# A change to a kernel

A Trainium2 kernel in raw Bass. Each change is traced through the code before it is run; then its result is given, and at the end why.

## The inputs

From the reference program:

~~~python
D_MODEL = 1024
BATCH = 1
SEQ = 512
DEPTH = 1
DEC_BATCH = 8
DEC_SEQ = 4
PAST_LEN = 4096
PAGE_SIZE = 128
D_CONV = D_MODEL
CONV_WIDTH = 31
CONV_BUF = CONV_WIDTH - 1
M_HEADS = 4
D_M = 2 * D_MODEL
DV = D_M // M_HEADS
DK = DV // 2
D_QK = M_HEADS * DK
D_FF = 4 * D_MODEL
CHUNK = 128
EPS = 1e-6
FGATE_BIAS_INIT = 3.0
IN_SIZES = (D_CONV, D_CONV, D_QK, D_QK, D_M, D_M, M_HEADS, M_HEADS, D_MODEL, D_MODEL)
D_IN = sum(IN_SIZES)
kernel_name = "conformer_mlstm_gated_hybrid_step"
_drawn_inputs = setup_inputs
def setup_inputs(seed: int = 0) -> dict:
    key = jax.random.key(seed)
    ks = jax.random.split(key, 32)
    nrm = jax.random.normal
    f32 = jnp.float32
    x_prompt = nrm(ks[0], (BATCH, SEQ, D_MODEL), f32)
    x_sample = nrm(ks[1], (DEC_BATCH, DEC_SEQ, D_MODEL), f32)
    state_conv = nrm(ks[2], (DEPTH, DEC_BATCH, CONV_BUF, D_CONV), f32)
    state_C = 0.1 * nrm(ks[3], (DEPTH, DEC_BATCH, M_HEADS, DV, DK), f32)
    state_n = 0.5 * nrm(ks[4], (DEPTH, DEC_BATCH, M_HEADS, DK), f32)
    state_m = nrm(ks[5], (DEPTH, DEC_BATCH, M_HEADS), f32)
    def gain(k, n):
        return 1.0 + 0.05 * nrm(k, (DEPTH, n), f32)
    f_start = sum(IN_SIZES[:7])
    b_in = 0.02 * nrm(ks[8], (DEPTH, D_IN), f32)
    b_in = b_in.at[:, f_start:f_start + M_HEADS].add(FGATE_BIAS_INIT)
    return {
        "x_prompt": x_prompt,
        "x_sample": x_sample,
        "state_conv": state_conv,
        "state_C": state_C,
        "state_n": state_n,
        "state_m": state_m,
        "g_pre_mix": gain(ks[6], D_MODEL),
        "w_in": nrm(ks[7], (DEPTH, D_MODEL, D_IN), f32) * D_MODEL ** -0.5,
        "b_in": b_in,
        "w_dw": nrm(ks[9], (DEPTH, CONV_WIDTH, D_CONV), f32) * CONV_WIDTH ** -0.5,
        "b_dw": 0.02 * nrm(ks[10], (DEPTH, D_CONV), f32),
        "g_cln": gain(ks[11], D_CONV),
        "b_cln": 0.02 * nrm(ks[12], (DEPTH, D_CONV), f32),
        "w_conv_out": nrm(ks[13], (DEPTH, D_CONV, D_MODEL), f32) * D_CONV ** -0.5,
        "g_mh": gain(ks[14], D_M),
        "w_m_out": nrm(ks[15], (DEPTH, D_M, D_MODEL), f32) * D_M ** -0.5,
        "w_o": nrm(ks[16], (DEPTH, D_MODEL, D_MODEL), f32) * D_MODEL ** -0.5,
        "g_post_mix": gain(ks[17], D_MODEL),
        "g_pre_ff": gain(ks[18], D_MODEL),
        "w_ff1": nrm(ks[19], (DEPTH, D_MODEL, D_FF), f32) * D_MODEL ** -0.5,
        "b_ff1": 0.02 * nrm(ks[20], (DEPTH, D_FF), f32),
        "w_ff2": nrm(ks[21], (DEPTH, D_FF, D_MODEL), f32) * D_FF ** -0.5,
        "b_ff2": 0.02 * nrm(ks[22], (DEPTH, D_MODEL), f32),
        "g_post_ff": gain(ks[23], D_MODEL),
    }
def setup_inputs(seed=0):
    import zlib
    import numpy as np
    out = dict(_drawn_inputs(seed))
    spreads = {}
    factors = {'b_cln': 5.042, 'b_ff1': 4.228, 'b_ff2': 6.01}
    for name, (base, spread) in spreads.items():
        noise = np.random.default_rng([zlib.crc32(name.encode()), seed]).standard_normal(out[name].shape)
        drawn = base * np.exp(spread * noise) if base else spread * noise
        out[name] = __import__('jax').numpy.asarray(drawn.astype(out[name].dtype))
    for name, factor in factors.items():
        out[name] = (out[name] * factor).astype(out[name].dtype)
    return out
~~~

## The kernel

This version passes the check below. Parts that the changes do not touch are left out, as marked.

~~~python
import math
import concourse.bass as bass
from concourse import mybir
from contextlib import ExitStack
P = 128
D_MODEL = 1024
KT = D_MODEL // P
SEQ = 512
DEC_B, DEC_T = 8, 4
NS = DEC_B * DEC_T
TT = SEQ + NS
FRONT = 256
BACK = TT - FRONT
PARTS = ((0, FRONT), (FRONT, TT))
EARLY = 288
LATE = TT - EARLY
ADDED = 6
LATE_TILES = ((0, 1), (1, 3), (3, 5), (5, 6), (6, 8))
WIDTH = 31
HIST = WIDTH - 1
SROW = HIST + DEC_T
UCOLS = HIST + SEQ + DEC_B * SROW
HEADS = 4
DV, DK = 512, 256
VT, QT = DV // P, DK // P
ST = SEQ // P
EPS = 1e-6
RING = 4
C_RING = 4
HID = 16
PERHEAD = 2 * QT + 2 * VT
C_GLU = 0
C_HEAD = C_GLU + 2 * KT
C_GATE = C_HEAD + HEADS * PERHEAD
C_CONV = C_GATE + 2 * KT
C_MEM = C_CONV + KT
C_OUT = C_MEM + 2 * KT
C_FF = C_OUT + KT
PERHALF = HID + 2 * KT
N_CHUNKS = C_FF + 2 * PERHALF
USES = ["q0", "q1", "k0", "k1", "v0", "kts", "v1", "v2", "v3", "v4",
        "o0", "cu0", "cu1", "o1", "cu2", "cu3", "o2", "o3",
        "pv0", "cu4", "cu5", "pv1", "cu6", "pv2", "cu7", "pv3"]
USES_HEAD = len(USES) // 2
BY_CHUNK = {"q0": 0, "q1": 1, "k0": 2, "k1": 3, "v4": 7, "o0": 8, "o1": 9, "o2": 10, "o3": 11}
BY_SLOT = [[n for n in USES[s::2] if n not in BY_CHUNK] for s in range(2)]
S_HEAD = KT
S_GATE = S_HEAD + HEADS * USES_HEAD
S_CONV = S_GATE + KT
S_MEM = S_CONV + KT // 2
S_OUT = S_MEM + KT // 2
S_FF = S_OUT + KT // 2
S_HALF = HID // 2 + KT // 2
COLS = {}
_at = 0
for _name, _n in (("b_ug", 8), ("b_ua", 8), ("b_q", 8), ("b_k", 8), ("b_o", 16), ("b_gc", 8), ("b_gm", 8),
                  ("b_dw", 8), ("g_cln", 8), ("b_cln", 8), ("g_pre_mix", 8), ("g_mh", 16), ("g_post_mix", 8),
                  ("g_pre_ff", 8), ("b_ff1", 32), ("b_ff2", 8), ("g_post_ff", 8)):
    COLS[_name] = _at
    _at += _n
N_COLS = _at
R_NEGM, R_M, R_WINTER, R_WK, R_DEC = 0, TT, 2 * TT, 2 * TT + NS, 2 * TT + 2 * NS
N_ROW = R_DEC + DEC_B
PT_AT = [0, 512, 896, 1152]
N_PT = 1280
ORDER = [0, 2, 4, 6, 1, 3, 5, 7]
QUAD = 4
APART = NS + NS // QUAD
ST_AT = [(0, 0), (1, 0), (2, 0), (1, 384), (2, 256)]
V_TAPS = [(5, 8), (8, 11), (11, 14)]
O_TAPS = [(14, 16), (16, 16), (16, 22), (22, 24)]
# ... lines 72 to 78 stand in the diff
        self.n, self.off = 0, 0
    def loop(self, i, per):
        self.start, self.per, self.off = self.n, per, i * per
    def leave(self, turns):
        assert self.n - self.start == self.per, (self.n - self.start, self.per)
        self.n, self.off = self.start + self.per * turns, 0
    def add(self):
        self.n += 1
        return self.off + self.n
def hybrid_layer(nc, xT, wstream, w_gates, cols, b_gates, b_v, w_dw, hist, c_in, n_in, m_in,
                 yT, conv_p, conv_s, c_p, n_p, m_p, c_s, n_s, m_s):
    f32, f32r = mybir.dt.float32, mybir.dt.float32r
    ALU = mybir.AluOpType
    ACT = mybir.ActivationFunctionType
    X = mybir.AxisListType.X
    rows_dram = nc.dram_tensor("head_rows", (HEADS, N_ROW), f32, kind="Internal").ap()
    ctx = ExitStack()
    with ctx:
        cursor = [4224]
        def at(name, shape, dt, where=None):
            size = 4
            for n in shape[1:]:
                size *= n
            size = (size + 31) // 32 * 32
            where_ = cursor[0] if where is None else where
            t = nc.alloc_sbuf_tensor_at(name, shape, dt, offset=where_)
            if where is None:
                cursor[0] += size
            assert max(cursor[0], where_ + size) <= 229344, (name, cursor[0])
            return t
        wraw = at("wraw", [P, 2, KT, P], f32)
        whi = at("whi", [P, RING, KT, P], f32r)
        wlo = at("wlo", [P, RING, KT, P], f32r)
        col = at("col", [P, N_COLS], f32)
        wdw = at("wdw", [P, KT, WIDTH], f32)
        ones = at("ones", [P, P], f32)
        ident = at("ident", [P, P], f32)
        causal = at("causal", [P, P], f32)
        causal_s = at("causal_s", [NS, DEC_B, DEC_T], f32)
        own = at("own", [NS, DEC_B], f32)
        nold = at("nold", [P, HEADS, QT, DEC_B], f32)
        nnew = at("nnew", [P, HEADS, QT, DEC_B], f32)
        npn = at("npn", [P, HEADS, QT], f32)
        eps = at("eps", [P, 1], f32)
        tiny = at("tiny", [P, 1], f32)
        ln_share = at("ln_share", [P, 1], f32)
        warm = at("warm", [P, 1], f32)
        acol = at("acol", [P, ST + 1, HEADS], f32)
        wkcol = at("wkcol", [NS, HEADS], f32)
        mcol = at("mcol", [P, HEADS], f32)
        sel = at("sel", [P, NS], f32)
        asmp = at("asmp", [P, KT, 2, NS], f32r, cursor[0])
        rst = at("rst", [P, TT], f32)
        xa0 = cursor[0]
# ... lines 133 to 151 left out
        vtok = at("vtok", [P, ST + 1, DV], f32)
        pt = at("pt", [P, N_PT], f32)
        kw = at("kw", [P, ST, DK], f32)
# ... lines 155 to 158 left out
        qT = at("qT", [P, QT, TT], f32)
        kT = at("kT", [P, QT, TT], f32)
        hb = at("hb", [P, N_ROW], f32)
        wkp = at("wkp", [P, ST], f32)
# ... lines 163 to 169 left out
        swin = at("swin", [P, DEC_B, DEC_T, WIDTH], f32, cursor[0] - 2 * SEQ * 4)
        sqacc = at("sqacc", [P, SEQ], f32)
        qm = at("qm", [P, QT, DEC_B * NS], f32)
        qn = at("qn", [P, QT, P], f32)
        pts = at("pts", [NS, P], f32)
        nd = at("nd", [P, QT, DEC_B], f32)
        kr = at("kr", [P, QT, DEC_B], f32)
# ... lines 177 to 179 left out
        cst = at("cst", [P, VT, DK], f32, cursor[0])
# ... lines 181 to 184 left out
        kn = at("kn", [P, QT, NS], f32, cursor[0])
        accs = at("accs", [P, 2, NS], f32)
        crg = at("crg", [P, C_RING, QT, DV], f32)
# ... lines 188 to 192 left out
        rout = at("rout", [HEADS, N_ROW], f32, rw)
        rw += N_ROW * 4
# ... lines 195 to 249 left out
        hsq_ready, hsum_ready, ss_ready, var_ready, std_ready = (sem(n) for n in (
            "hsq_ready", "hsum_ready", "ss_ready", "var_ready", "std_ready"))
        kl_ready, kst_ready = sem("kl_ready"), sem("kst_ready")
        np_used, nn_ready = sem("np_used"), sem("nn_ready")
# ... lines 254 to 285 left out
        def own_columns(ap):
            return bass.AP(ap.tensor, ap.offset, [ap.ap[0], [NS + DEC_T, DEC_B], [1, DEC_T]])
# ... lines 288 to 303 left out
        def _(sp):
# ... lines 305 to 317 left out
            sp.dma_start(nold[:, :, :, :], n_in).then_inc(const_in, 16)
# ... lines 319 to 343 left out
        def _(pool):
# ... lines 345 to 354 left out
            pool.memset(row["one"][:, SEQ:TT].rearrange("h (b t) -> h b t", t=DEC_T)[:, :, 0:1], 0.0).then_inc(one_ready, 1)
# ... lines 356 to 359 left out
            pool.affine_select(out=causal_s[:, :, :], in_=causal_s[:, :, :], compare_op=ALU.is_ge, fill=-1e30, base=0,
                               pattern=[[DEC_T, DEC_B], [1, DEC_T]], channel_multiplier=-1).then_inc(pool_step, 1)
            pool.wait_ge(pool_step, 12)
            pool.affine_select(out=causal_s[:, :, :], in_=causal_s[:, :, :], compare_op=ALU.is_ge, fill=-1e30, base=0,
                               pattern=[[-DEC_T, DEC_B], [0, DEC_T]], channel_multiplier=1).then_inc(pool_step, 1)
            pool.affine_select(out=own[:, :], in_=own[:, :], compare_op=ALU.is_ge, fill=0.0, base=0,
                               pattern=[[-DEC_T, DEC_B]], channel_multiplier=1).then_inc(pool_step, 1)
            pool.wait_ge(pool_step, 14)
            pool.affine_select(out=own[:, :], in_=own[:, :], compare_op=ALU.is_ge, fill=0.0, base=DEC_T - 1,
                               pattern=[[DEC_T, DEC_B]], channel_multiplier=-1).then_inc(pool_step, 1)
# ... lines 370 to 382 left out
            def pack(ct):
# ... lines 384 to 388 left out
                src = u[:, ct, HIST + SEQ:].rearrange("p (b r) -> p b r", r=SROW)[:, :, DEC_T:SROW]
# ... lines 390 to 400 left out
            def rows_load(h):
                pool.dma_start(hb[:, :], rows_dram[bass.ds(h, 1), :].broadcast_to([P, N_ROW])).then_inc(hb_in, 16)
            def bias_load(h):
                pool.dma_start(bv[:, :], b_v[bass.ds(h, 1), :].broadcast_to([P, DV])).then_inc(bv_in, 16)
# ... lines 405 to 447 left out
            pool.wait_ge(nn_ready, 2 * HEADS)
            pool.dma_start(n_s, nnew[:, :, :, :]).then_inc(small_saved, 16)
# ... lines 450 to 452 left out
        def _(act):
# ... lines 454 to 514 left out
            def gate_weights():
                act.wait_ge(rex_ready, 3)
                act.activation(rout[:, R_WINTER:N_ROW], rout[:, R_WINTER:N_ROW], ACT.Exp).then_inc(rex_done, 1)
# ... lines 518 to 546 left out
            for s in range(ST + 1):
                n = P if s < ST else NS
# ... lines 549 to 554 left out
            with act.Fori(0, HEADS) as h:
                def use(name):
                    return wait_filled(act, h, name)
# ... lines 558 to 564 left out
                act.activation(hb[:, R_M:R_M + SEQ], hb[:, R_M:R_M + SEQ], ACT.Exp, bias=ln_share[:, :], scale=-2.0).then_inc(expm_ready, 1)
                act.wait_ge(rowT_used, ST + 6)
                act.activation(wkp[:, :], acol[:, 0:ST, bass.ds(h, 1)].rearrange("p s a -> p (s a)"), ACT.Exp,
                               bias=hb[:, R_NEGM + SEQ - 1:R_NEGM + SEQ]).then_inc(wkp_ready, 1)
                for s in range(ST - 1):
                    act.activation(pt[:, PT_AT[s] + P:PT_AT[s] + SEQ - P * s], hb[:, R_NEGM + P * (s + 1):R_NEGM + SEQ],
                                   ACT.Exp, bias=acol[:, s, bass.ds(h, 1)]).then_inc(w_ready, 1)
                split(5)
                s = use("k0")
                act.activation(kT[:, 0:1, :], slot(s), ACT.Identity, bias=c("b_k", 2 * h)).then_inc(drained[s], 1)
                split(6)
                split(7)
                s = use("k1")
                act.activation(kT[:, 1:2, :], slot(s), ACT.Identity, bias=c("b_k", 2 * h + 1)).then_inc(drained[s], 1)
                act.wait_ge(w_diag, 5 * h + 5)
                apart(act)
                for s in range(ST):
# ... lines 582 to 584 left out
                act.activation(d, d, ACT.Exp, bias=acol[0:NS, ST, bass.ds(h, 1)]).then_inc(w_ready, 1)
                act.wait_ge(bv_in, 16 * h + 16)
                s = use("kts")
# ... lines 588 to 606 left out
                act.activation(vst[0:NS, :], vtok[0:NS, ST, :], ACT.Copy).then_inc(vs_hi, 1)
                act.activation(vst[64:96, :], vtok[0:NS, ST, :], ACT.Copy).then_inc(vs_all, 1)
# ... lines 609 to 612 left out
                for k in range(VT):
                    if k > 0:
                        split(11 + k)
                    s = use(f"o{k}")
# ... lines 617 to 619 left out
                    if k == 1:
                        act.wait_ge(sden_ready, h + 1)
                        act.activation(sst[:, 0:1], side[:, 2, 0:1], ACT.Abs).then_inc(sden_abs, 1)
                        act.activation(npn[:, bass.ds(h, 1), :], side[:, 2:3, P:P + QT], ACT.Copy).then_inc(np_used, 1)
                act.preload_act_table_set("natural_log_exp_and_others")
                def weighted_square(k):
                    s = use(f"pv{k}")
                    if k >= 2:
                        act.wait_ge(hsum_ready, VT * h + (k - 1))
                    act.activation(sqh[:, k % 2, :], psum[s][:, 0, :], ACT.Square).then_inc(hsq_ready, 1)
# ... lines 630 to 832 left out
        def _(dve):
            V = nc.vector
            st = Steps()
            def mark(ins):
                ins.then_inc(dve_step, 1)
                return st.add()
# ... lines 839 to 888 left out
            def up_gated(j):
# ... lines 890 to 894 left out
                V.scalar_tensor_tensor(new, fr[:, 1, SEQ:TT].rearrange("p (b t) -> p b t", t=DEC_T), c("b_ua", j),
                                       sg[:, SEQ:TT].rearrange("p (b t) -> p b t", t=DEC_T), ALU.add, ALU.mult).then_inc(u_full, 1)
# ... lines 897 to 916 left out
            def glu(i, after={}):
                for k in range(4):
                    lo(i, 4, k + 3)
                    if k % 2 == 1:
# ... lines 921 to 926 left out
                        V.scalar_tensor_tensor(new, across(psum[1][:, :, :], SEQ, TT).rearrange("p (b t) -> p b t", t=DEC_T),
                                               c("b_ua", j), sg[:, SEQ:TT].rearrange("p (b t) -> p b t", t=DEC_T),
# ... lines 929 to 931 left out
            seq = lambda name: row[name][:, SEQ:TT].rearrange("h (b t) -> h b t", t=DEC_T)
            def gate_logits():
# ... lines 934 to 936 left out
                n = mark(V.tensor_tensor(sqs[0:36, :], across(side[0:36, 0:2, :]), rst[0:36, :], ALU.mult))
                dve.wait_ge(dve_step, n)
                n = mark(V.tensor_scalar(row["fg"][:, :], sqs[32:36, :], bg[32:36, :], None, ALU.add))
                dve.wait_ge(dve_step, n)
                V.scalar_tensor_tensor(row["ex"][:, :], row["fg"][:, :], -1.0, row["fg"][:, :], ALU.mult, ALU.min).then_inc(fx_ready, 1)
                ig = mark(V.tensor_scalar(row["ig"][:, :], sqs[0:4, :], bg[0:4, :], None, ALU.add))
            def gate_decay():
                dve.wait_ge(ln_ready, 1)
                lf = mark(V.scalar_tensor_tensor(row["fg"][:, :], row["fg"][:, :], 0.0, row["ex"][:, :], ALU.min, ALU.subtract))
                dve.wait_ge(dve_step, lf)
                n = mark(V.tensor_tensor_scan(row["B"][:, :], row["one"][:, :], row["fg"][:, :], 0.0, ALU.mult, ALU.add))
                dve.wait_ge(dve_step, n)
            def gate_max():
                n = mark(V.tensor_tensor(row["a"][:, :], row["ig"][:, :], row["B"][:, :], ALU.subtract))
                dve.wait_ge(dve_step, n)
                mark(V.tensor_tensor_scan(row["M"][:, 0:SEQ], row["a"][:, 0:SEQ], row["a"][:, 0:SEQ], 0.0, ALU.max, ALU.max))
                n = mark(V.tensor_tensor(seq("M")[:, :, 0], seq("a")[:, :, 0], m0[:, :], ALU.max))
                for t in range(1, DEC_T):
                    dve.wait_ge(dve_step, n)
                    n = mark(V.tensor_tensor(seq("M")[:, :, t], seq("M")[:, :, t - 1], seq("a")[:, :, t], ALU.max))
                dve.wait_ge(dve_step, n)
            def gate_rows():
                mark(V.tensor_tensor(rout[:, R_M:R_M + TT], row["B"][:, :], row["M"][:, :], ALU.add))
                mark(V.tensor_scalar(rout[:, R_NEGM:R_NEGM + TT], row["M"][:, :], -1.0, None, ALU.mult))
                last = seq("M")[:, :, DEC_T - 1]
                V.tensor_tensor(rout[:, R_WINTER:R_WK].rearrange("h (b t) -> h b t", t=DEC_T),
                                m0[:, :].rearrange("h (b a) -> h b a", a=1).broadcast_to([HEADS, DEC_B, DEC_T]), seq("M"),
                                ALU.subtract).then_inc(rex_ready, 1)
                V.tensor_tensor(rout[:, R_WK:R_DEC].rearrange("h (b t) -> h b t", t=DEC_T), seq("a"),
                                seq("M")[:, :, DEC_T - 1:DEC_T].broadcast_to([HEADS, DEC_B, DEC_T]), ALU.subtract).then_inc(rex_ready, 1)
                V.tensor_tensor(rout[:, R_DEC:N_ROW], m0[:, :], last, ALU.subtract).then_inc(rex_ready, 1)
# ... lines 968 to 984 left out
            dve.wait_ge(rowT_used, ST + 6)
# ... lines 986 to 989 left out
            with dve.Fori(0, HEADS) as h:
                st.loop(h, DVE_PER_HEAD)
                hh = bass.ds(h, 1)
                def use(name):
                    return wait_filled(dve, h, name)
# ... lines 995 to 998 left out
                def taps(first, last):
                    for tap in range(first, last):
                        for q in range(2):
                            w = wdw[:, bass.ds(2 * h + q, 1), tap].rearrange("p a -> p (a)")
                            src = tile(u, 2 * h + q, tap, SEQ)
                            sum_ = accp[:, q:q + 1, :]
                            if tap == 0:
                                ins = V.tensor_scalar(sum_, src, w, c("b_dw", 2 * h + q), ALU.mult, ALU.add)
                            else:
                                if tap > first:
                                    dve.wait_ge(dve_step, conv_at[q])
                                elif q == 0:
                                    dve.wait_ge(dve_step, conv_at[1])
                                ins = V.scalar_tensor_tensor(sum_, src, w, sum_, ALU.mult, ALU.add)
                            if tap == WIDTH - 1:
                                ins.then_inc(conv_sum, 1)
                            else:
                                conv_at[q] = mark(ins)
                def sample_products(q):
                    rows = tile(u, 2 * h + q, HIST + SEQ, DEC_B * SROW)
                    windows = bass.AP(rows.tensor, rows.offset, [rows.ap[0], [SROW, DEC_B], [1, DEC_T], [1, WIDTH]])
                    w = wdw[:, bass.ds(2 * h + q, 1), :].rearrange("p (a b) w -> p a b w", a=1)
                    return mark(V.tensor_tensor(swin[:, :, :, :], windows, w.broadcast_to([P, DEC_B, DEC_T, WIDTH]), ALU.mult))
                def sample_sum(q, n):
                    dve.wait_ge(dve_step, n)
                    return mark(V.tensor_reduce(accs[:, q, :].rearrange("p (b t) -> p b t", t=DEC_T), swin[:, :, :, :], X, ALU.add))
                conv_at = [0] * 2
                split(3)
                s = use("q0")
                V.tensor_scalar(qT[:, 0:1, :], slot(s), c("b_q", 2 * h), DK ** -0.5, ALU.add, ALU.mult).then_inc(drained[s], 1)
                taps(0, 2)
                split(4)
                s = use("q1")
                V.tensor_scalar(qT[:, 1:2, :], slot(s), c("b_q", 2 * h + 1), DK ** -0.5, ALU.add, ALU.mult).then_inc(drained[s], 1)
                dve.wait_ge(hb_in, 16 * h + 16)
                for s in range(ST):
                    V.tensor_tensor(pt[:, PT_AT[s]:PT_AT[s] + P], hb[:, R_NEGM + P * s:R_NEGM + P * (s + 1)], causal[:, :],
                                    ALU.add).then_inc(w_diag, 1)
                V.tensor_tensor(spread(pts[:, :]), by_quad(hb[0:NS, R_NEGM + SEQ:R_NEGM + TT]),
                                by_quad(causal_s[:, :, :].rearrange("s b t -> s (b t)")), ALU.add).then_inc(w_diag, 1)
                was_drained("q0")
                was_drained("q1")
                qd = [own_columns(qm[:, kk, :]) for kk in range(QT)]
                for kk in range(QT):
                    V.tensor_tensor(qd[kk], qT[:, kk, SEQ:TT].rearrange("p (b t) -> p b t", t=DEC_T),
                                    hb[:, R_WINTER:R_WK].rearrange("p (b t) -> p b t", t=DEC_T), ALU.mult).then_inc(ops_ready, 1)
                split(5)
                dve.wait_ge(ops_ready, 5 * h + 2)
                for kk in range(QT):
                    old = nold[:, hh, kk, :].rearrange("p a (j i c) -> p (a j) i c", j=QUAD, c=1)
                    V.tensor_tensor(spread(qn[:, kk, :]).rearrange("p j (i t) -> p j i t", t=DEC_T),
                                    qd[kk].rearrange("p (j i) t -> p j i t", j=QUAD),
                                    old.broadcast_to([P, QUAD, DEC_B // QUAD, DEC_T]), ALU.mult).then_inc(ops_ready, 1)
                split(6)
# ... lines 1053 to 1069 stand in the diff
                    s = use(f"v{s_}")
                    V.tensor_tensor(vtok[:, s_, :], psum[s][:, 0, :], bv[:, :], ALU.add).then_inc(drained[s], 1)
                    if s_ == 0:
                        dve.wait_ge(kh_ready, h + 1)
                        V.tensor_tensor(kwl[:, :], kws[:, :], kwh[:, :].bitcast(f32), ALU.subtract).then_inc(kl_ready, 1)
                    if s_ >= 2:
                        if s_ == 3:
                            dve.wait_ge(dve_step, sums_at)
                        n = sample_products(s_ - 2)
                    if s_ == 1:
                        dve.wait_ge(kt_used, ST * h + ST)
                        n = mark(V.tensor_tensor(ksum[:, :], kw[:, 0, :], kw[:, 1, :], ALU.add))
                        dve.wait_ge(dve_step, n)
                        n = mark(V.tensor_tensor(ksum[:, :], ksum[:, :], kw[:, 2, :], ALU.add))
                        dve.wait_ge(dve_step, n)
                        V.tensor_tensor(ksum[:, :], ksum[:, :], kw[:, 3, :], ALU.add).then_inc(ksum_ready, 1)
                    if s_ == 3:
                        dve.wait_ge(pt_ready, 5 * h + 5)
                        w = mark(V.tensor_tensor(sqacc[:, P:SEQ], pt[:, P:SEQ], pt[:, PT_AT[1]:PT_AT[2]], ALU.add))
                        dve.wait_ge(dve_step, w)
                        w = mark(V.tensor_tensor(sqacc[:, 2 * P:SEQ], sqacc[:, 2 * P:SEQ], pt[:, PT_AT[2]:PT_AT[3]], ALU.add))
                        dve.wait_ge(dve_step, w)
                        V.tensor_tensor(sqacc[:, 3 * P:SEQ], sqacc[:, 3 * P:SEQ], pt[:, PT_AT[3]:N_PT], ALU.add).then_inc(wsum_ready, 1)
                    if s_ < 3:
                        taps(*V_TAPS[s_])
                    if s_ >= 2:
                        sums_at = sample_sum(s_ - 2, n)
                    if s_ == 2:
                        dve.wait_ge(st_ready, 5 * h + 5)
                        dve.wait_ge(w_ready, 8 * h + 2 * ST)
                        for q in range(ST + 1):
                            bank, at_ = ST_AT[q]
                            if q < ST:
                                w_ = SEQ - P * q
                                d = pt[:, PT_AT[q]:PT_AT[q] + w_]
                                V.tensor_tensor(d, d, side[:, bank, at_:at_ + w_], ALU.mult).then_inc(pt_ready, 1)
                            else:
                                d = spread(pts[:, :])
                                V.tensor_tensor(d, d, by_quad(side[0:NS, bank, at_:at_ + NS]), ALU.mult).then_inc(pt_ready, 1)
                split(8)
                s = use("v4")
                n = mark(V.tensor_tensor(vtok[0:NS, ST, :], psum[s][0:NS, 0, :], bv[0:NS, :], ALU.add))
                dve.wait_ge(dve_step, n)
                V.tensor_tensor(vtok[0:NS, ST, :], psum[s][NS:2 * NS, 0, :], vtok[0:NS, ST, :], ALU.add).then_inc(drained[s], 1)
                split(9)
                dve.wait_ge(vs_hi, h + 1)
                V.tensor_tensor(vst[NS:2 * NS, :], vtok[0:NS, ST, :], vst[0:NS, :].bitcast(f32), ALU.subtract).then_inc(ops_ready, 1)
                dve.wait_ge(den_squared, h + 1)
                V.scalar_tensor_tensor(sqacc[:, :], hb[:, R_M:R_M + SEQ], CAP, sqacc[:, :], ALU.min, ALU.max).then_inc(d_ready, 1)
                def update(n):
                    s = use(f"cu{n}")
                    b = ORDER[n]
                    V.scalar_tensor_tensor(crg[:, n % C_RING, :, :], crg[:, n % C_RING, :, :], hb[:, R_DEC + b:R_DEC + b + 1],
                                           psum[s][:, :, :], ALU.mult, ALU.add).then_inc(drained[s], 1)
                for k in range(VT):
                    if k == 0:
                        update(0)
                        split(10)
                        update(1)
                    if k == 1:
                        update(2)
                        update(3)
                    split(11 + k)
                    taps(*O_TAPS[k])
                    if k == 1:
                        dve.wait_ge(sden_abs, h + 1)
                        sd = mark(V.tensor_tensor(sst[:, 0:1], sst[:, 0:1], mcol[:, hh], ALU.max))
# ... lines 1137 to 1149 stand in the diff
                        dve.wait_ge(d_ready, h + 1)
                    V.tensor_tensor(sqacc[:, :], sqacc[:, :], sqh[:, k % 2, :], ALU.add).then_inc(hsum_ready, 1)
                    if k == VT - 1:
# ... lines 1153 to 1158 stand in the diff
                dve.wait_ge(hst_ready, h + 1)
                for k in range(VT):
                    d = tile(hm, 4 * h + k, SEQ, NS)
                    V.scalar_tensor_tensor(d, side[:, 3:4, NS * k:NS * (k + 1)], c("g_mh", 4 * h + k), d, ALU.mult,
                                           ALU.mult).then_inc(hst_used, 1)
                dve.wait_ge(std_ready, h + 1)
                was_drained("pv3")
                apart(dve)
                for k in range(VT):
                    d = tile(hm, 4 * h + k, 0, SEQ)
                    ins = V.scalar_tensor_tensor(d, d, c("g_mh", 4 * h + k), sqacc[:, :].rearrange("p (a t) -> p a t", a=1), ALU.mult, ALU.mult)
                    if k < VT - 1:
                        mark(ins)
                    else:
                        ins.then_inc(head_done, 1)
                dve.wait_ge(conv_copied, 4 * h + 4)
            st.leave(HEADS)
            dve.wait_ge(head_done, HEADS)
            dve.wait_ge(cst_saved, 16 * HEADS)
            for s in range(C_RING):
                dve.wait_ge(c_saved[s], 16 * (DEC_B // C_RING) * HEADS)
            dve.wait_ge(dve_step, st.n)
            dve.wait_ge(conv_copied, 4 * HEADS)
            n = mark(V.memset(sqs[:, :], 0.0))
            for j in range(1, KT):
                dve.wait_ge(dve_step, n)
                ins = V.tensor_tensor(mu[:, :], u[:, 0, 0:TT] if j == 1 else mu[:, :], u[:, j, 0:TT], ALU.add)
                if j < KT - 1:
                    n = mark(ins)
                else:
                    ins.then_inc(conv_ready, 1)
            for k in range(3, 6):
                lo(0, 4, C_GATE + k)
            dve.wait_ge(mean_ready, 1)
            n = mark(V.tensor_scalar(mu[:, :], across(side[:, 2:4, :]), 1.0 / D_MODEL, None, ALU.mult))
            dve.wait_ge(dve_step, n)
            def centred(j):
                V.tensor_tensor(tile(u, j, 0, TT), tile(u, j, 0, TT), mu[:, :].rearrange("p (a t) -> p a t", a=1),
                                ALU.subtract).then_inc(xc_ready, 1)
            for j in range(2):
                centred(j)
            for j in range(KT):
                if j + 2 < KT:
                    centred(j + 2)
                add_square(KT + j, j % 4)
                if j in (1, 4, 6):
                    lo(0, 4, C_GATE + {1: 6, 4: 7, 6: 8}[j])
            for k in range(9, 11):
                lo(0, 4, C_GATE + k)
            dve.wait_ge(root_ready, 2)
            with dve.Fori(0, KT // 4) as i:
                for k in range(4):
                    j = 4 * i + k
                    V.scalar_tensor_tensor(tile(u, j), tile(u, j), c("g_cln", j), rst3, ALU.mult, ALU.mult).then_inc(cn_ready, 1)
# ... lines 1213 to 1239 left out
            n = mark(V.memset(sqs[:, :], 0.0))
# ... lines 1241 to 1308 left out
            n = mark(V.memset(sqs[:, :], 0.0))
# ... lines 1310 to 1374 left out
            for a, b in LATE_TILES:
                d = y[:, a:b, EARLY:TT]
                V.tensor_tensor(d, d, rst3[:, :, EARLY:TT].broadcast_to([P, b - a, LATE]), ALU.mult).then_inc(late_scaled, b - a)
# ... lines 1378 to 1381 left out
        def _(pe):
# ... lines 1383 to 1445 left out
            for s in range(ST + 1):
                n_ = P if s < ST else NS
                pe.transpose(side[0:n_, 3, 4 * s:4 * s + 4], row["a"][:, P * s:P * s + n_], ident[0:4, 0:4])
            pe.transpose(side[0:NS, 3, 20:24], rout[:, R_WK:R_DEC], ident[0:4, 0:4])
# ... lines 1450 to 1452 left out
            with pe.Fori(0, HEADS) as h:
                def use(name):
                    n = USES.index(name)
                    free(n % 2, USES_HEAD * h + (S_HEAD + n // 2))
                    return n % 2
                def was_drained(name):
                    wait_drained(pe, h, name)
                def chunk(name, k):
                    w = ring(h, PERHEAD, C_HEAD + k)
                    s = use(name)
# ... lines 1463 to 1473 left out
                    return ins
                def scores():
                    pe.wait_ge(kt_used, ST * h + ST)
                    apart(pe)
                    for q in range(ST + 1):
                        bank, at_ = ST_AT[q]
                        n_, w_ = (P, SEQ - P * q) if q < ST else (NS, NS)
                        for kk in range(QT):
                            ins = mm(side[0:n_, bank, at_:at_ + w_], kT[:, kk, P * q:P * q + n_], qT[:, kk, P * q:P * q + w_],
                                     kk == 0, kk == QT - 1)
                        ins.then_inc(st_ready, 1)
                s = use("v0")
                for places in (range(0, 2), range(2, 4)):
                    for k in places:
                        ring(h, PERHEAD, C_HEAD + 4 + k)
                    ins = values(0, places)
                ins.then_inc(ready[s], 1)
                was_drained("k1")
                s = use("kts")
                for kk in range(QT):
                    ins = pe.transpose(psum[s][0:NS, 0, P * kk:P * (kk + 1)], kT[:, kk, SEQ:TT], ident[:, :])
                ins.then_inc(ready[s], 1)
                was_drained("q0")
                was_drained("q1")
                apart(pe)
                for half in range(2):
                    for q in range(2):
                        for kk in range(QT):
                            t = P * (2 * half + q)
                            ins = pe.transpose(side[:, half, DK * q + P * kk:DK * q + P * (kk + 1)], kT[:, kk, t:t + P], ident[:, :])
                    ins.then_inc(kt_ready, 1)
                for q in range(1, ST):
                    s = use(f"v{q}")
                    values(q, range(4)).then_inc(ready[s], 1)
                    if q == 2:
                        scores()
                s = use("v4")
                for kt in range(KT):
                    both = asmp[:, kt, :, :].rearrange("p a t -> p (a t)")
                    for a in (whi, wlo):
                        ins = mm(psum[s][0:2 * NS, 0, :].rearrange("p (c m) -> p c m", m=P), both, a[:, :, kt, :],
                                 kt == 0 and a is whi, kt == KT - 1 and a is wlo)
                ins.then_inc(chunk_done, 4)
                def readout(i):
                    for j in range(QUAD):
                        n = QUAD * i + j
                        pe.wait_ge(c_loaded[n % C_RING], 16 * (DEC_B // C_RING) * h + 16 * (n // C_RING + 1))
                    for kk in range(QT):
                        for j in range(QUAD):
                            n = QUAD * i + j
                            b = ORDER[n]
                            ins = mm(side[NS * j:NS * (j + 1), 3, :], qm[:, kk, NS * b:NS * (b + 1)], crg[:, n % C_RING, kk, :],
                                     i == 0 and kk == 0, i == 1 and kk == QT - 1)
# ... lines 1527 to 1537 stand in the diff
                    ins.then_inc(ready[s], 1)
                def new_state(v, tiles=range(ST)):
                    half, r = divmod(v, 2)
                    for q in tiles:
                        ins = mm(side[:, half, DK * r:DK * (r + 1)], vtok[:, q, P * v:P * (v + 1)], kw[:, q, :], q == 0, q == ST - 1)
                    if r == 1 and q == ST - 1:
                        ins.then_inc(cc_ready, 1)
                pe.wait_ge(pt_ready, 5 * h + 5)
                pe.wait_ge(wsum_ready, h + 1)
                mm(side[:, 0, 0:P], ones[:, :], pt[:, 0:P], True, True)
                mm(side[:, 0, P:SEQ], ones[:, :], sqacc[:, P:SEQ], True, True).then_inc(den_ready, 1)
                readout(0)
                chunk("o0", 8)
                pe.wait_ge(ops_ready, 5 * h + 5)
                pe.wait_ge(vs_all, h + 1)
                pe.wait_ge(kst_ready, 3 * DEC_B * (h + 1))
                outer(0)
                mm(side[:, 3, :], pts[:, :], vtok[0:NS, ST, :], False, False)
                outer(1)
                chunk("o1", 9)
                outer(2)
                pe.wait_ge(ksum_ready, h + 1)
                for kk in range(QT):
                    mm(side[:, 2, P + kk:P + kk + 1], ksum[:, P * kk:P * (kk + 1)], ones[:, 0:1], True, True)
                mm(side[:, 2, 0:1], pts[:, :], ones[0:NS, 0:1], True, False)
                for kk in range(QT):
                    ins = mm(side[:, 2, 0:1], qn[:, kk, :], ones[:, 0:1], False, kk == QT - 1)
                ins.then_inc(sden_ready, 1)
                outer(3)
                chunk("o2", 10)
                chunk("o3", 11)
                pe.wait_ge(den_squared, h + 1)
                new_state(0)
                weighted(0)
                readout(1).then_inc(snum_ready, 1)
                outer(4)
                for k in range(1, VT):
                    outer(4 + k)
                    if k == VT - 1:
                        new_state(k, range(2))
                    else:
                        new_state(k)
                    weighted(k)
                new_state(VT - 1, range(2, ST))
                pe.wait_ge(hs_norm, h + 1)
                apart(pe)
                for k in range(VT):
                    ins = mm(side[:, 3, NS * k:NS * (k + 1)], hs[:, P * k:P * (k + 1)], sel[:, :], True, True)
                ins.then_inc(hst_ready, 1)
                pe.wait_ge(hsum_ready, VT * h + VT)
                pe.wait_ge(np_used, h + 1)
                mm(side[:, 2, :], ones[:, :], sqacc[:, :], True, True).then_inc(ss_ready, 1)
            def alternate(i, k, c0, s0, xhi, xlo, arrive=None):
                w = ring(i, 4, c0 + k)
                free(k % 2, 2 * i + (s0 + k // 2))
                product(k % 2, w, xhi, xlo, arrive=arrive).then_inc(chunk_done, 1)
            for k in range(KT):
                alternate(0, k, C_GATE, S_GATE, ahi, alo)
                if k == 2:
                    pe.wait_ge(conv_ready, 1)
                    column_sums(mu, 2).then_inc(mean_ready, 1)
                if k == 5:
                    pe.wait_ge(sq_added, 2 * KT)
                    column_sums(sqs, 0).then_inc(stat_ready, 1)
            with pe.Fori(0, KT // 4) as i:
                for k in range(4):
                    alternate(i, k, C_GATE + KT, S_GATE + KT // 2, ahi, alo)
            with pe.Fori(0, KT // 4) as i:
                for k in range(4):
                    alternate(i, k, C_CONV, S_CONV, bhi, blo, (opnd_lo, KT) if k == 0 else None)
            def double(i, k, c0, s0, xhi, xlo, made):
                w = ring(i, 4, c0 + k)
                s = k // 2
                if k % 2 == 0:
                    free(s, i + s0)
                arrive = (made[0], made[1] + KT * k) if k < 2 else None
                product(s, w, xhi, xlo, k % 2 == 0, k % 2 == 1, KT * (k % 2), arrive).then_inc(chunk_done, 1)
            with pe.Fori(0, KT // 2) as i:
                for k in range(4):
                    double(i, k, C_MEM, S_MEM, mhi, mlo, (mem_lo, 0))
            for j in range(KT - 2):
                alternate(0, j, C_OUT, S_OUT, bhi, blo, (opnd_lo, 2 * KT) if j == 0 else None)
            def half_part(s, w, g, xhi, xlo, kt):
                for n, (a, b) in enumerate(((whi, xhi), (whi, xlo), (wlo, xhi))):
                    ins = mm(piece(psum[s] if s < 2 else side[:, 2:4, :], g), a[:, w, kt, :], b[:, kt, slice(*PARTS[g])],
                             kt == 0 and n == 0, kt == KT - 1 and n == 2)
                return ins
            for s in range(2):
                w = ring(0, 4, C_OUT + KT - 2 + s)
                free(s, S_OUT + KT // 2 - 1)
                for kt in range(KT):
                    ins = half_part(s, w, 0, bhi, blo, kt)
                ins.then_inc(o_front, 1)
            for s in range(2):
                w = (C_OUT + KT - 2 + s) % RING
                for kt in range(KT):
                    ins = half_part(s, w, 1, bhi, blo, kt)
                    if s == 0 and kt == 2:
                        pe.wait_ge(o_added, 2)
                        mm(piece(side, 0), ones[:, :], sqs[:, 0:FRONT], True, True).then_inc(o_stat, 1)
                ins.then_inc(chunk_done, 1)
# ... lines 1639 to 1707 left out
def kernel(x_prompt, x_sample, state_conv, state_C, state_n, state_m, g_pre_mix, w_in, b_in, w_dw, b_dw, g_cln, b_cln,
# ... lines 1709 to 1744 left out
    ins = dict(
# ... lines 1746 to 1748 left out
        c_in=arr(state_C)[0].transpose(1, 0, 3, 2).reshape(HEADS * DEC_B, QT, P, DV).transpose(0, 2, 1, 3),
        n_in=arr(state_n)[0].reshape(DEC_B, HEADS, QT, P).transpose(3, 1, 2, 0),
        m_in=arr(state_m)[0].T)
    outs = dict(yT=(P, KT, TT), conv_p=(P, KT, HIST), conv_s=(P, KT, DEC_B, HIST), c_p=(HEADS, VT, P, DK), n_p=(P, HEADS, QT),
                m_p=(HEADS, 1), c_s=(HEADS * DEC_B, P, QT, DV), n_s=(P, HEADS, QT, DEC_B), m_s=(HEADS, NS))
# ... lines 1754 to 1767 left out
    return (y[:SEQ].reshape(1, SEQ, D_MODEL), y[SEQ:].reshape(DEC_B, DEC_T, D_MODEL),
            conv_of_p, got["c_p"].reshape(1, 1, HEADS, DV, DK), got["n_p"].transpose(1, 2, 0).reshape(1, 1, HEADS, DK),
            got["m_p"].reshape(1, 1, HEADS), conv_of_s, c_of_s.reshape(1, DEC_B, HEADS, DV, DK),
            got["n_s"].transpose(3, 1, 2, 0).reshape(1, DEC_B, HEADS, DK), got["m_s"][:, DEC_T - 1::DEC_T].T.reshape(1, DEC_B, HEADS))
~~~

## The check

Each version is built for the chip and then run in the instruction-level simulator with its race detector on. The run must end, and the outputs must be finite and agree with the reference within bounds. A version can fail by a data race, a semaphore race, a deadlock, NaN or inf, wrong values, a read of memory that it has not written, or a refusal by the build. The simulator fills memory that was never written with NaN and refuses most reads of bytes that still belong to an earlier tile. The race detector takes semaphore waits and drains, with what follows from them, as order. Queue order serves between TensorE's matmuls and transposes, except in the row-tile case below; on another engine it does not order a compute instruction's write after an earlier compute instruction's read, whatever the distance. It also counts as data races, when nothing orders them, two engines on one PSUM bank and 32-partition quadrant, reads included; two matmuls from different row tiles of one tiling mode into one bank and quadrant; and two Pool instructions in which different Q7 cores both read or both write the same 16 partitions, the cores being counted from each operand's start partition. A wait on an engine's compute instruction covers its earlier compute instructions. Most reads of SBUF or PSUM bytes last written under another tensor's name are refused, padding included.

## Change 1, to the kernel above

~~~diff
--- before.py
+++ after.py
@@ -72,7 +72,7 @@
 PV_TAPS = [(24, 25), (25, 26), (26, 27), (27, 27)]
 SHARE = EPS * DV / P
 CAP = SHARE * 1e36
-DVE_PER_HEAD = 79
+DVE_PER_HEAD = 76
 SQUARES_BEHIND = {2: (0, 1, 2), 3: (3, 4, 5), 4: (6, 7)}
 class Steps:
     def __init__(self):
@@ -1053,17 +1053,15 @@
                 taps(2, 4)
                 split(7)
                 was_drained("k1")
-                n = 0
-                for kk in range(QT):
-                    n = mark(V.tensor_tensor(kn[:, kk, :], kT[:, kk, SEQ:TT], hb[:, R_WK:R_DEC], ALU.mult))
-                for kk in range(QT):
-                    n = mark(V.tensor_tensor(nd[:, kk, :], nold[:, hh, kk, :].rearrange("p a b -> p (a b)"), hb[:, R_DEC:N_ROW], ALU.mult))
+                mark(V.tensor_tensor(kn[:, :, :], kT[:, :, SEQ:TT],
+                                     hb[:, R_WK:R_DEC].rearrange("p (a b) -> p a b", a=1).broadcast_to([P, QT, NS]), ALU.mult))
+                n = mark(V.tensor_tensor(nd[:, :, :], nold[:, hh, :, :].rearrange("p a k b -> p (a k) b"),
+                                         hb[:, R_DEC:N_ROW].rearrange("p (a b) -> p a b", a=1).broadcast_to([P, QT, DEC_B]), ALU.mult))
                 dve.wait_ge(dve_step, n)
-                for kk in range(QT):
-                    n = mark(V.tensor_reduce(kr[:, kk, :], kn[:, kk, :].rearrange("p (b t) -> p b t", t=DEC_T), X, ALU.add))
+                n = mark(V.tensor_reduce(kr[:, :, :], kn[:, :, :].rearrange("p k (b t) -> p k b t", t=DEC_T), X, ALU.add))
                 dve.wait_ge(dve_step, n)
-                for kk in range(QT):
-                    V.tensor_tensor(nnew[:, hh, kk, :].rearrange("p a b -> p (a b)"), nd[:, kk, :], kr[:, kk, :], ALU.add).then_inc(nn_ready, 1)
+                V.tensor_tensor(nnew[:, hh, :, :].rearrange("p a k b -> p (a k) b"), nd[:, :, :], kr[:, :, :],
+                                ALU.add).then_inc(nn_ready, QT)
                 taps(4, 5)
                 dve.wait_ge(bv_in, 16 * h + 16)
                 for s_ in range(ST):
@@ -1137,13 +1135,12 @@
                         dve.wait_ge(dve_step, sd)
                         V.reciprocal(sst[:, 1:2], sst[:, 0:1]).then_inc(srec_ready, 1)
                 for k in range(VT):
-                    if k > 0:
-                        update(4 + k)
                     s = USES.index(f"pv{k}") % 2
-                    dve.wait_ge(hsq_ready, VT * h + (k + 1))
                     d = tile(hm, 4 * h + k, 0, SEQ)
                     if k < VT - 1:
+                        use(f"pv{k}")
                         V.tensor_tensor(d, d, psum[s][:, 0:1, :], ALU.mult).then_inc(drained[s], 1)
+                    dve.wait_ge(hsq_ready, VT * h + (k + 1))
                     if k >= 1:
                         dve.wait_ge(hsum_ready, VT * h + k)
                     else:
@@ -1153,6 +1150,8 @@
                         V.tensor_tensor(d, d, psum[s][:, 0:1, :], ALU.mult).then_inc(drained[s], 1)
                     if k == 0:
                         update(4)
+                    if k + 1 < VT:
+                        update(5 + k)
                     taps(*PV_TAPS[k])
                 taps(27, WIDTH - 1)
                 taps(WIDTH - 1, WIDTH)
@@ -1527,11 +1526,15 @@
                     return ins
                 def outer(n):
                     s = use(f"cu{n}")
+                    if n == 5:
+                        pe.wait_ge(hsq_ready, VT * h + 1)
                     for kk in range(QT):
                         ins = mm(psum[s][:, kk, :], kst[:, n, P * kk:P * (kk + 1)], vst[:, :], True, True)
                     ins.then_inc(ready[s], 1)
                 def weighted(k):
                     s = use(f"pv{k}")
+                    if k >= 2:
+                        pe.wait_ge(hsq_ready, VT * h + k)
                     for q in range(ST):
                         ins = mm(psum[s][:, 0, P * q:SEQ], vtok[:, q, P * k:P * (k + 1)], pt[:, PT_AT[q]:PT_AT[q] + SEQ - P * q],
                                  q == 0, q == ST - 1)
~~~

### Trace

1. Hunks in the diff's order.
 - `DVE_PER_HEAD` goes from 79 to 76, the number of `mark` calls per head.
 - The key-sum block: two-trip loops over `kk` for `kn`, `nd`, `kr` and `nnew` become one instruction each. SBUF `kT`, `nold`, `hb`; semaphores `dve_step` and `nn_ready`, the latter now raised by `QT`.
 - DVE loop over the pv tiles: the leading `update(4 + k)` goes, `use(f"pv{k}")` is added before the product for k = 0, 1, 2, and the `hsq_ready` wait moves below that product. `psum[s][:, 0, :]`, `drained[s]`.
 - `update(5 + k)` is added near the end of each of the first three trips. `crg`, `psum` for `cu5` to `cu7`.
 - PE: `outer(5)` waits `hsq_ready` for VT·h + 1, and `weighted(k)` for k ≥ 2 waits VT·h + k.

2. Is 76 the right count? The old block marked `kn` twice, `nd` twice and `kr` twice, six in all. The new block marks each once, three in all. `nnew` was never marked. 79 − 3 = 76, and no mark changes in the later hunks, so the assertion in `leave` holds if it held before.

3. Are the merged operands legal? `kT[:, :, SEQ:TT]` is [128, 2, 32], and `hb[:, R_WK:R_DEC]` broadcasts with step 0 to [128, 2, 32]. `nold[:, hh, :, :]` as `p (a k) b` merges a size-1 dim with k (step 8), giving [128, 2, 8]. The reduction reads [128, 2, 8, 4] along X and writes [128, 2, 8]. All are in SBUF with partitions from dim 0 alone, and each has at most three free dims; `swin` in `sample_sum` is reduced at that same rank. Shapes agree.

4. Are these values ordered? The wait on `nd`'s mark n covers the earlier `kn`, and the reduction comes after it. The wait on `kr`'s mark precedes `nnew`, so both its inputs are complete. `kn` shares its offset with `accs`, both 2 × 32 × 4 = 256 bytes; `accs` is first written by `sample_sum` after the reduction's wait, and `kn` is fully rewritten in the next head before it is read. `nn_ready` rises by 2 per head, and the Pool engine's `wait_ge(nn_ready, 2 * HEADS)` sees 8 after head 3. That block closes clean.

5. Slots for the pv stage. `USES` indices: pv0 = 18, cu4 = 19, cu5 = 20, pv1 = 21, cu6 = 22, pv2 = 23, cu7 = 24, pv3 = 25. With `n % 2`, slot 0 holds pv0, cu5, cu6, cu7, and slot 1 holds cu4, pv1, pv2, pv3.

6. Can the moved waits cycle? Head 0, VT = 4:
 - Trip 0: DVE takes pv0, drains slot 0, waits `hsq_ready` ≥ 1, adds, runs `update(4)` and `update(5)`. PE issues `outer(4)` and then `outer(5)`, the latter after slot 0 is drained and `hsq_ready` ≥ 1. ACT's square of pv0 has no `hsum_ready` wait.
 - Trip 1: `weighted(1)` follows cu4's drain; DVE drains pv1, waits `hsq_ready` ≥ 2, and then takes cu6.
 - Trip 2: `weighted(2)` needs pv1 drained and `hsq_ready` ≥ 2. ACT's square of pv2 waits `hsum_ready` ≥ 1, which DVE raised on trip 0.
 - Trip 3: `weighted(3)` needs pv2 drained and `hsq_ready` ≥ 3; ACT then waits `hsum_ready` ≥ 2, raised on trip 1.
 Every wait points backwards, so the printed lines show no cycle.

7. Does PE overwrite a tile that ACT still reads? `drained[s]` by DVE used to follow `hsq_ready` and so covered ACT's read as well. That implication is gone, and the added PE waits replace it: pv0 is overwritten by `outer(5)` after count 1, pv1 by `weighted(2)` after count 2, pv2 by `weighted(3)` after count 3. For pv3, DVE still waits for count 4 before its product raises `drained`. Write after read is closed for all four.

8. `crg`: does `update(5)` overtake `readout(1)`, which reads all four ring places? `outer(5)` is issued on PE after `readout(1)`, and its `ready[s]` increment covers the earlier matmuls. DVE takes cu5 through `use("cu5")`, so the early call is ordered.

9. What orders DVE against ACT on the pv bank itself? ACT reads it in `act.activation(sqh[:, k % 2, :], psum[s][:, 0, :], ACT.Square).then_inc(hsq_ready, 1)` after `use(f"pv{k}")`. DVE now reads it in `V.tensor_tensor(d, d, psum[s][:, 0:1, :], ALU.mult)` after the same kind of wait, and `dve.wait_ge(hsq_ready, VT * h + (k + 1))` stands one statement too late to order them. Both engines are released by PE's `ready[s]` for pv0.

10. Could another wait put one before the other? In DVE's direction, before pv0's product in head 0 no retained wait reaches `hsq_ready` ≥ 1; PE's new `hsq_ready` wait sits in `outer(5)`, after `weighted(0)`, and does not delay pv0's `ready`. In ACT's direction, squares 0 and 1 have no DVE wait inside `weighted_square`. Its call sites are left out, but ACT is unchanged, and in the passing kernel DVE's product k came after `hsq_ready` k + 1. An ACT wait for that product before square k would therefore have been a cycle there, so no hidden ACT wait can supply this order. For k = 2, ACT's `hsum_ready` wait reaches only trip 0's sum, which precedes DVE's product on pv2.

11. Is a pair of reads a fault? Both cover 128 partitions × 512 fp32 of one 2 KiB bank, hence the same bank and all four quadrants. The Trainium skill's PSUM page says ScalarE and VectorE reads colliding on one bank and quadrant raise `PSUM_COLLISION` and mostly return wrong data. The check counts unordered two-engine access to a bank and quadrant as a data race, reads included. The pair is unordered for pv0, pv1 and pv2 in every head; pv3 keeps its wait.

12. Weighing: counts, shapes, ring reuse and progress all close. The unordered ACT square and DVE product on `psum[0][:, 0, :]` at pv0 of head 0 is present on every schedule, since nothing in either queue joins them. No earlier fault was found. The forecast is a data race report for a PSUM bank conflict, first at pv0, between `ACT.Square` and the DVE product.

Verdict before the run: it fails with a data race (chance of passing: 4 in 100).

### Result

The version failed with a data race.

~~~text
PsumBankConflict: PSUM bank conflict (core 0): DVE READ(product0) and the earlier Activation READ(product0) both use PSUM bank 0, partitions 0-31, and nothing orders them: the earlier instruction is Activation instruction #135 and engine DVE is only synchronized with Activation instructions through #133.
Prior Instruction I-945 : ACT Activation wait:S[ready0]>=R[Activation_tmp_942] out=[dt.float32@sqh_102_set:[[1024, 128], [1, 512]]] in=[dt.float32@product0_set:[[1024, 128], [1, 512]], 0, 1, 0] func=ActivationFunctionType.Square  update:S[hsq_ready]++1
Current Instruction I-3289 : DVE TensorTensor out=[dt.float32@hm_75_set:R[DVE_tmp_3294][[8704, 128], [1, 512]]] in=[dt.float32@hm_75_set:R[DVE_tmp_3294][[8704, 128], [1, 512]], dt.float32@product0_set:[[1024, 128], [1, 512]]] op=AluOpType.mult  update:S[drained0]++1
~~~

## Trying a fix

Steps 9 to 11 found it. The message's pair is ACT's `Square` (Activation #135, which raises `hsq_ready`) and DVE's pv0 product on `product0`, bank 0, partitions 0-31; DVE knows Activation only through #133. The `hsq_ready` wait must stand before all three early products.

~~~diff
--- before.py
+++ after.py
@@ -1138,8 +1138,8 @@
                     s = USES.index(f"pv{k}") % 2
                     d = tile(hm, 4 * h + k, 0, SEQ)
+                    dve.wait_ge(hsq_ready, VT * h + (k + 1))
                     if k < VT - 1:
                         use(f"pv{k}")
                         V.tensor_tensor(d, d, psum[s][:, 0:1, :], ALU.mult).then_inc(drained[s], 1)
-                    dve.wait_ge(hsq_ready, VT * h + (k + 1))
                     if k >= 1:
                         dve.wait_ge(hsum_ready, VT * h + k)
~~~

Each product now follows its square, so no pair of reads on a pv bank stays unordered. Square 2 needs only trip 0's sum and square 3 only trip 1's, so the moved wait closes no cycle. The PE waits become redundant but harmless. The mark count stays 76, and the merged operations and early updates remain. The remaining risk is a fault after pv0, in the left-out lines or a later head, that the first report hid; it looks small. Chance of passing: 93 in 100.

The patched version passed the check.

The pass bears out that the moved wait removes the reported fault at pv0, and it shows no such pair left at pv1 or pv2; the patched version was not run on a chip. It gives up overlapping ACT's square with DVE's product on one pv tile, which the rule forbids. The merged key-sum operations and the early `update(5 + k)` stay. The PE waits and `use(f"pv{k}")` now repeat order that the moved wait supplies.

## Why change 1 failed

Two engines may not touch one PSUM bank and 32-partition quadrant unless something orders them, reads included; the page's check states this. A shared release by PE's `ready[s]` orders neither reader against the other. Before the change, DVE took `hsq_ready` ahead of its product, so ACT's read was complete first. A chip would be harmed when the two reads overlap, as the error in step 11 describes; this version was not run on one.

The trace in hindsight. The forecast was right. Step 9 decided it by putting the product against the `hsq_ready` wait one statement later and finding one shared release. Recounted: 79 − 3 = 76, the pv0 to pv3 indices 18, 21, 23, 25, and `nn_ready` at 8 all hold. Step 10 rests partly on left-out ACT lines, bridged by the sound argument that a hidden ACT wait for the product would have been a cycle in the passing kernel; the message settles the DVE direction for pv0. The claims for pv1 and pv2 follow from the printed lines and that same argument, but no run showed them failing. The patched version's pass bears out the block of step 4 and, with the wait moved, the progress argued in step 6.

To carry over. When a semaphore wait is moved below a PSUM read to start that read earlier, check whether the wait was also what kept another engine's access, read or write, to the same bank and quadrant apart; a producer's shared `ready` releases both readers and orders neither.
